# A change to a kernel

A Trainium2 kernel in Tile. Each change is traced through the code before it is run; then its result is given, and at the end why.

## The inputs

From the reference program:

~~~python
D_MODEL = 1024
BATCH = 1
SEQ = 256
DEPTH = 2
GRID_W = 64
CTX_LEN = 256
N_MIXERS = 4
HEAD_DIM = 64
ATTN_SCALE = HEAD_DIM ** -0.5
ROPE_THETA = 10000.0
NORM_EPS = 1e-6
Q_BLOCK = 128
N_MOD = 6
DA_HEADS = D_MODEL // (2 * HEAD_DIM)
NA_HEADS = D_MODEL // HEAD_DIM
NA_ROWS_MAX = 8
NA_COLS = 16
LRU_WIDTH = D_MODEL
LRU_BLOCK = 256
LRU_BLOCKS = LRU_WIDTH // LRU_BLOCK
LRU_CONV = 4
LRU_C = 8.0
GQA_Q_HEADS = D_MODEL // HEAD_DIM
GQA_KV_HEADS = GQA_Q_HEADS // 4
D_FF = 4 * D_MODEL
N_FOX = 6
N_DSA = 5
N_SB = 5
N_IDX_HEADS = 8
IDX_DIM = 64
TOPK_MAX = 256
N_MEM = 256
N_CA_HEADS = 4
CA_HEAD_DIM = 128
D_FF_2 = 2816
N_BRANCH = 3
HALF_STEP = 0.5
FGATE_BIAS_OFFSET = 3.0
FOX_W = N_FOX * HEAD_DIM
DSA_W = N_DSA * HEAD_DIM
SB_W = N_SB * HEAD_DIM
CA_W = N_CA_HEADS * CA_HEAD_DIM
IN_SPLITS = (3 * FOX_W, N_FOX, 3 * DSA_W, N_IDX_HEADS * IDX_DIM, IDX_DIM, N_IDX_HEADS, 3 * SB_W, N_BRANCH * D_MODEL)
_drawn_inputs = setup_inputs
def setup_inputs(seed=0):
    out = dict(first_inputs(seed))
    for name, value in second_inputs(seed + 1).items():
        if name != "x":
            out[name + "_2"] = value
    return out
def setup_inputs(seed=0):
    import zlib
    import numpy as np
    out = dict(_drawn_inputs(seed))
    spreads = {}
    factors = {'norm1_g': 6.374,
     'norm2_g': 3.005,
     'a_q_norm_g': 8.0,
     'a_k_norm_g': 8.0,
     'a_lambda_q1': 4.54,
     'a_lambda_k1': 5.833,
     'a_lambda_q2': 4.504,
     'a_lambda_k2': 5.464,
     'a_subln_g': 5.749,
     'b_q_norm_g': 8.0,
     'b_k_norm_g': 8.0,
     'b_rpb': 8.0,
     'ffn1_norm_2': 4.157,
     'mix_norm_2': 2.883,
     'b_fgate_2': 49.704,
     'ca_norm_2': 8.0,
     'mem_norm_2': 8.0,
     'ffn2_norm_2': 5.457,
     'final_norm_2': 7.895}
    for name, (base, spread) in spreads.items():
        noise = np.random.default_rng([zlib.crc32(name.encode()), seed]).standard_normal(out[name].shape)
        drawn = base * np.exp(spread * noise) if base else spread * noise
        out[name] = jnp.asarray(drawn.astype(out[name].dtype))
    for name, factor in factors.items():
        out[name] = (out[name] * factor).astype(out[name].dtype)
    return out
~~~

## The kernel

This version passes the check below. Parts that the changes do not touch are left out, as marked.

~~~python
import math
from contextlib import ExitStack, contextmanager
import numpy as np
import concourse.bass as bass
import concourse.tile as tile
from concourse import mybir
F32 = mybir.dt.float32
F32R = mybir.dt.float32r
BF16 = mybir.dt.bfloat16
I32 = mybir.dt.int32
AF = mybir.ActivationFunctionType
OP = mybir.AluOpType
# ... lines 13 to 15 left out
D = 1024
KD = D // P
# ... lines 18 to 70 left out
class Nothing:
    def __getattr__(self, _):
# ... lines 73 to 75 left out
    def __getitem__(self, _):
# ... lines 77 to 81 left out
class Stream:
    def __init__(self, net, plan, tag, raw, pre, width, queue):
        self.net, self.plan, self.tag, self.raw, self.pre, self.width = net, plan, tag, raw, pre, width
# ... lines 85 to 91 left out
    def more(self):
        if not self.net.dry:
            while self.loaded < min(self.prepped + self.raw, len(self.plan)):
                self.load(self.loaded)
    def load(self, j):
        raw = self.net.t(self.pool, [P, self.width], F32, self.tag + "raw", bufs=self.raw)
        self.raw_t[j] = raw
        for np_, off, dims, src in self.plan[j][0]:
            dst = raw[0:np_, off:off + int(np.prod(dims))]
# ... lines 101 to 106 left out
    def prep(self, j):
        nc = self.net.nc
        raw = self.raw_t.pop(j)
        hi = self.net.t(self.pool, [P, self.width], F32R, self.tag + "hi", bufs=self.pre)
        lo = self.net.t(self.pool, [P, self.width], F32R, self.tag + "lo", bufs=self.pre)
        for np_, a, b in self.plan[j][1]:
            nc.scalar.activation(hi[0:np_, a:b], raw[0:np_, a:b], AF.Copy)
            nc.vector.tensor_tensor(lo[0:np_, a:b], raw[0:np_, a:b], hi[0:np_, a:b].bitcast(F32), op=OP.subtract)
# ... lines 115 to 140 left out
class Net:
# ... lines 142 to 153 left out
    def t(self, pool, shape, dt, tag, bufs=None):
        ring = self.rings.setdefault((id(pool), tag), [pool, 0, []])
        bufs = bufs or 1
        if len(ring[2]) < bufs:
            self.uid += 1
            ring[2].append(pool.tile(shape, dt, tag=f"{tag}_{len(ring[2])}", name=f"{tag}_{self.uid}"))
# ... lines 160 to 177 left out
    def pool(self, name, **kw):
        return self.tc.tile_pool(name=name, bufs=1, reuse_waits="tile", **kw)
    @contextmanager
    def shifted(self, off):
        if self.dry:
            yield
            return
        p = self.tc.cur_priority
        self.tc.cur_priority = p + off
        yield
        self.tc.cur_priority = p
# ... lines 189 to 197 left out
    def rsqrt(self, y, ms):
# ... lines 199 to 203 left out
        nc.vector.tensor_scalar(y.bitcast(I32), y.bitcast(I32), -1.0, MAGIC, op0=OP.mult, op1=OP.add)
        for _ in range(3):
            if w == 1:
                nc.vector.scalar_tensor_tensor(t, y, y, ms, op0=OP.mult, op1=OP.mult)
                nc.vector.tensor_scalar(t, t, -0.5, 1.5, op0=OP.mult, op1=OP.add)
                nc.vector.tensor_tensor(y, t, y, op=OP.mult)
            else:
                nc.vector.tensor_tensor(t, y, y, op=OP.mult)
                nc.vector.scalar_tensor_tensor(t, t, -0.5, ms, op0=OP.mult, op1=OP.mult)
                nc.vector.scalar_tensor_tensor(y, t, 1.5, y, op0=OP.add, op1=OP.mult)
    def rstd(self, ss, w, n):
        ms = self.sm(w)
        self.nc.vector.tensor_scalar(ms, ss, 1.0 / n, EPS, op0=OP.mult, op1=OP.add)
# ... lines 217 to 219 left out
    def rstd_ln(self, ss, w, n):
# ... lines 221 to 224 left out
        nc.vector.tensor_scalar(ms, ss, 1.0 / n, EPS, op0=OP.mult, op1=OP.add)
        nc.vector.tensor_tensor(t, y, y, op=OP.mult)
        nc.vector.scalar_tensor_tensor(t, t, -0.5, ms, op0=OP.mult, op1=OP.mult)
        nc.vector.scalar_tensor_tensor(y, t, 1.5, y, op0=OP.add, op1=OP.mult)
        return y
    def row_rstd(self, X):
# ... lines 231 to 235 left out
        self.nc.vector.tensor_scalar(ms, ss[:, 0:1], ss[:, 1:2], EPS, op0=OP.add, op1=OP.add)
# ... lines 237 to 242 left out
    def split_cols(self, hi, lo, ps, g, b, n):
# ... lines 244 to 247 left out
        else:
            v = self.t(self.bp, [P, n], F32, "shv", bufs=4)
            nc.scalar.activation(hi, ps, AF.Identity, scale=g, bias=b)
            nc.vector.tensor_scalar(v, ps, g, b, op0=OP.mult, op1=OP.add)
# ... lines 252 to 284 left out
    def proj_tm(self, hT, toks, W, c0, n, evac, nk=KD, hold=False):
        hi, lo = hT
        accs = [self.pa() for _ in toks]
# ... lines 288 to 295 left out
        if hold:
            ws = [self.wk(W, k0, kn, c0, n) for k0, kn in steps]
            for i in range(len(toks)):
# ... lines 299 to 302 left out
                evac(i, accs[i])
                self.tick()
                yield
            return
        for k0, kn in steps:
            w = self.wk(W, k0, kn, c0, n)
            for i in range(len(toks)):
                mms(i, k0, kn, w)
                if i == len(toks) - 1:
                    self.done()
                if k0 + kn == nk:
                    evac(i, accs[i])
                self.tick()
                yield
    def fm(self, hT, t0, nt, W, c0, n, outs, st=None):
        hi, lo = hT
        st = st or self.s
        kper = min(KD, st.width // n)
        first = [i == 0 or outs[i][0] is not outs[i - 1][0] for i in range(len(outs))]
        last = [i == len(outs) - 1 or outs[i][0] is not outs[i + 1][0] for i in range(len(outs))]
        for k0 in range(0, KD, kper):
            whi, wlo = st.wk(W, k0, kper, c0, n)
            for f, (bank, o) in enumerate(outs):
                m = min(P, n - f * P)
                fs = slice(f * P, f * P + m)
                for kk in range(kper):
                    k = k0 + kk
                    self.mm3(bank[0:m, o:o + nt], whi[:, kk, fs], wlo[:, kk, fs], hi[:, k, t0:t0 + nt], lo[:, k, t0:t0 + nt],
                             k == 0 and first[f], k == KD - 1 and last[f])
            st.done()
    def out1024(self, lhs, n, W, f0, accs, first, last, evac=None, nxt=None, tail=4):
        hi, lo = lhs
        def mm(i, h, f, w):
            s = slice(h * 512, (h + 1) * 512)
            self.mm3(accs[i][h], hi[:, f, i * P:(i + 1) * P], lo[:, f, i * P:(i + 1) * P], w[0][:, 0, s], w[1][:, 0, s],
                     first and f == 0, last and f == n - 1)
        tail = tail if last else 0
        for f in range(n - tail):
            w = self.wk(W, f0 + f, 1, 0, D)
            for i in range(2):
                for h in range(2):
                    mm(i, h, f, w)
            self.done()
            self.tick()
            yield
        if not last:
            return
        ws = [(f, self.wk(W, f0 + f, 1, 0, D)) for f in range(n - tail, n)]
        trans = None
        for i in range(2):
            for h in range(2):
                for f, w in ws:
                    mm(i, h, f, w)
                    if i and h:
                        self.done()
                with self.tc.high_priority():
                    evac(i, h)
                if i == 1 and h == 0 and trans:
                    trans()
            trans = nxt(i) if nxt else None
            yield
        self.pending = trans
    def run(self, *gens):
        for gen in gens:
            for _ in gen:
                pass
    def chain(self, *gens):
        for gen in gens:
            yield from gen
    def weave(self, a, b, na=1, nb=1):
        live = [a, b]
        while any(live):
            for x, n in ((0, na), (1, nb)):
                for _ in range(n):
                    if live[x] is not None:
                        try:
# ... lines 379 to 384 stand in the diff
            t()
    def pipe(self, units, stages, lags):
        n = len(units)
        st = [{} for _ in units]
        for i in range(n + max(lags)):
            for s, lag in reversed(list(zip(stages, lags))):
                if 0 <= i - lag < n:
                    s(units[i - lag], st[i - lag])
                    yield
    def tap(self, name, tiles):
        if self.dry or name not in self.taps:
            return
        ap = self.taps[name]
        for i, x in enumerate(tiles):
            self.nc.sync.dma_start(ap[i * P:(i + 1) * P], x)
    def build(self):
        with ExitStack() as es:
            pool = lambda name: es.enter_context(self.pool(name))
            self.const = pool("const")
            self.small = pool("small")
            self.work = pool("work")
            wpool = pool("wpool")
            ps = es.enter_context(self.tc.tile_pool(name="psum", bufs=1, space=PSUM))
            self.banks = [self.t(ps, [P, 512], F32, f"bank{i}") for i in range(8)]
            self.split_banks()
            self.dram = es.enter_context(self.tc.tile_pool(name="dr", bufs=1, space=bass.MemoryType.DRAM))
            self.setup(wpool)
            right = ExitStack()
            with self.pool("blk1") as bp:
                self.block1(bp, right)
            with self.pool("blk2") as bp:
                self.block2(bp)
            self.finish()
            right.close()
    def setup(self, wpool):
        nc, A = self.nc, self.A
        tl = lambda shape, tag, dt=F32: self.t(self.const, shape, dt, tag)
        cst = tl([P, C_END], "cst")
        self.cc = lambda o, n: cst[:, o:o + n]
        self.cst = cst
        self.ident = self.cc(C_ID, P)
        self.gcol = tl([P, 112], "gcol")
        self.cs = tl([P, KD, 4], "cs", F32R)
        self.cv = tl([P, 2, KD], "cv")
        self.rc, self.rs = tl([P, 2, 64], "rc"), tl([P, 2, 64], "rs")
        with self.pool("setup") as ph:
            crow = self.t(ph, [16, P], F32, "crow")
            nc.scalar.dma_start(crow[0:8], A["c"].rearrange("o (k p) -> (o k) p", p=P))
            nc.scalar.dma_start(crow[8:16], A["c_ctx"].rearrange("(k p) -> k p", p=P))
            nc.scalar.dma_start(cst, A["shape_constants"])
            self.s.start(wpool)
            pi = self.t(ph, [P, 2], I32, "pi")
            for i in range(2):
                nc.gpsimd.dma_start(pi[:, i:i + 1], A["positions_2"][:, i * P:(i + 1) * P].rearrange("o p -> p o"))
            grow = self.t(ph, [112, P], F32, "grow")
            for i, g in enumerate(GAINS):
                nc.gpsimd.dma_start(grow[i * 16:(i + 1) * 16], A[g].rearrange("l (k p) -> (l k) p", p=P))
            crs = self.t(ph, [16, P], F32, "crs")
            nc.scalar.activation(crs, crow, AF.Silu)
            ps = self.pb()
            nc.tensor.matmul(ps[:, 0:16], crs, self.ident[0:16, 0:16], start=True, stop=True)
            nc.vector.tensor_copy(self.cv, ps[:, 0:16].rearrange("p (w k) -> p w k", w=2))
            for w in range(2):
                src = self.cv[:, w]
                nc.scalar.activation(self.cs[:, :, w], src, AF.Copy)
                nc.vector.tensor_tensor(self.cs[:, :, 2 + w], src, self.cs[:, :, w].bitcast(F32), op=OP.subtract)
            ps = self.pb()
            nc.tensor.matmul(ps[:, 0:112], grow, self.ident[0:112, 0:112], start=True, stop=True)
            nc.vector.tensor_copy(self.gcol, ps[:, 0:112])
            self.rope_tables(ph, pi)
    def gain(self, name, l):
        base = GAINS.index(name) * 16 + l * 8
        return lambda k: self.gcol[:, base + k:base + k + 1]
    def mod_row(self, ph, l, js):
        nc, A = self.nc, self.A
        for h in range(2):
            for j in js:
                M = self.t(ph, [5, 512], F32, "mrow", bufs=2)
                nc.gpsimd.dma_start(M[4:5, :], A["b_mod"][l:l + 1, j * D + h * 512:j * D + (h + 1) * 512])
                ps = self.pf()
                for k0 in range(0, KD, 2):
                    whi, wlo = self.wk(A["w_mod"][l], k0, 2, j * D + h * 512, 512)
                    for kk in range(2):
                        k = k0 + kk
                        nc.tensor.matmul(ps[0:4, :], self.cs[:, k, :], whi[:, kk], start=k == 0, stop=False)
                        nc.tensor.matmul(ps[0:4, :], self.cs[:, k, :], wlo[:, kk], start=False, stop=k == KD - 1)
                    self.done()
                    yield
                nc.vector.tensor_copy(M[0:4, :], ps[0:4, :])
                ps = self.pf()
                for k in range(4):
                    nc.tensor.matmul(ps[:, 2 * k:2 * k + 2], M[:, k * P:(k + 1) * P], self.cst[0:5, C_SELT:C_SELT + 2],
                                     start=True, stop=True)
                self.mod_out(l, j, ps, h * 4, 4)
    def mod_out(self, l, j, ps, k0, nk):
        dst = self.mod[l, j][:, 2 * k0:2 * (k0 + nk)]
        if j not in (1, 4):
            self.nc.vector.tensor_copy(dst, ps[:, 0:2 * nk])
        else:
            base = (0 if j == 1 else 16) + l * 8 + k0
            v = lambda x, w: x.rearrange("p (k w) -> p k w", w=2)[:, :, w]
            for w in range(2):
                self.nc.vector.scalar_tensor_tensor(v(dst, w), v(ps[:, 0:2 * nk], w), 1.0, self.gcol[:, base:base + nk],
                                                    op0=OP.add, op1=OP.mult)
    def mod_sums(self, l, j, ws):
        nc, A = self.nc, self.A
        accs = []
        for w in ws:
            acc = self.t(self.mp, [P, D], F32, "macc", bufs=2)
            nc.gpsimd.memset(acc, 0.0)
            nc.gpsimd.dma_start(acc[0:1, :], A["b_mod"][l:l + 1, j * D:(j + 1) * D])
            accs.append(acc)
        for k in range(KD):
            raw = self.t(self.mp, [P, D], F32, "mraw", bufs=2)
            nc.gpsimd.dma_start(raw, A["w_mod"][l][k * P:(k + 1) * P, j * D:(j + 1) * D])
# ... lines 500 to 507 stand in the diff
                for k in range(KD):
# ... lines 509 to 514 stand in the diff
            for h in range(2):
                ps = self.pb()
                for k in range(4):
                    c = 2 * (4 * h + k) + w
                    self.nc.tensor.matmul(ps[:, k * P:(k + 1) * P], self.mod[l, j][:, c:c + 1].to_broadcast([P, P])
                                          if not self.dry else 0, self.ident, start=True, stop=True)
                self.nc.scalar.activation(self.gate[w][:, h * 512:(h + 1) * 512], ps, AF.Copy)
    def modc(self, l, j, w):
        return lambda k: self.mod[l, j][:, 2 * k + w:2 * k + w + 1]
    def block1(self, bp, right):
        nc, A = self.nc, self.A
        self.bp = bp
        tl = lambda shape, tag, dt=F32: self.t(bp, shape, dt, tag)
        self.mod = {(l, j): tl([P, 16], f"mod{l}{j}") for l in range(2) for j in range(6)}
        hgs = ["a_q_norm_g", "a_k_norm_g", "b_q_norm_g", "b_k_norm_g"]
        hgc = tl([P, 5], "hgc")
        for i, g in enumerate(hgs):
            for s in range(2):
                nc.gpsimd.dma_start(hgc[s * 64:(s + 1) * 64, i:i + 1], A[g].rearrange("o d -> d o"))
        nc.gpsimd.dma_start(hgc[:, 4:5], A["a_subln_g"].rearrange("o d -> d o"))
        self.hgc = hgc
        self.hgs = tl([P, 5], "hgs")
        for i, s in enumerate((0.125, 1.0, 0.125, 1.0, 1.0 - LAM_INIT)):
            nc.vector.tensor_scalar(self.hgs[:, i:i + 1], hgc[:, i:i + 1], s, None, op0=OP.mult)
        self.layer0(right)
    def bias_scratch(self):
        rp = self.A["b_rpb"]
        self.scr = self.t(self.dram, [16, 7, 64, P], F32, "rpbx")
        if not self.dry:
            for h in range(16):
                self.nc.gpsimd.dma_start(self.scr[h], bass.AP(tensor=rp.tensor, offset=rp.offset + (h * 15 + 4) * 31 - 48,
                                                              ap=[[31, 7], [0, 64], [1, P]]))
    def hT_tiles(self, pool, n):
        return (self.t(pool, [P, KD, n], F32R, "hThi"), self.t(pool, [P, KD, n], F32R, "hTlo"))
    def qk_group(self, ph, i, acc, dst, dsel, col, tabs, ticks):
        nc = self.nc
        sq = self.t(ph, [P, 512], F32, "sq", bufs=1)
        qs = self.t(ph, [P, 512], F32, "qs", bufs=3)
        nc.scalar.activation(sq, acc, AF.Square)
        nc.scalar.activation(qs, acc, AF.Copy)
        ss = self.sm(8)
        g3 = lambda x: x.rearrange("p (g d) -> p g d", d=64)
        nc.vector.tensor_reduce(ss, g3(sq), axis=AX, op=OP.add)
        r = self.rstd_ln(ss, 8, 64)
        nc.vector.tensor_tensor(g3(qs), g3(qs), r[:, :, None].to_broadcast([P, 8, 64]) if not self.dry else 0, op=OP.mult)
        if tabs is not None:
            C, S = tabs
            t1 = self.t(ph, [P, 512], F32, "rt", bufs=1)
            g4 = lambda x: x.rearrange("p (g i w) -> p g i w", w=2, i=32)
            bc = lambda x: x[:, None, :].to_broadcast([P, 8, x.shape[-1]]) if not self.dry else 0
            for w in range(2):
                nc.vector.tensor_tensor(g4(t1)[:, :, :, w], g4(qs)[:, :, :, 1 - w],
                                        bc(S.rearrange("p (i w) -> p i w", w=2)[:, :, w]), op=OP.mult)
            nc.vector.tensor_tensor(g3(qs), g3(qs), bc(C), op=OP.mult)
            nc.vector.tensor_tensor(qs, qs, t1, op=OP.add)
        def trans():
            ps = self.pb()
            for j in range(4):
                nc.tensor.transpose(ps[:, j * P:(j + 1) * P], qs[:, j * P:(j + 1) * P], self.ident)
            src = ps.rearrange("p (j t) -> p j t", j=4)
            nc.scalar.activation(dst[:, dsel, i * P:(i + 1) * P], src, AF.Copy, scale=1.0 if col is None else col)
        self.defer(ticks, trans)
    def residual(self, X, acc, gate, h):
        s = slice(h * 512, (h + 1) * 512)
        self.nc.vector.tensor_tensor(acc, acc, gate[:, s], op=OP.mult)
        self.nc.vector.tensor_tensor(X[:, s], X[:, s], acc, op=OP.add)
    def layer0(self, right):
        nc, A = self.nc, self.A
        cc = self.cc
        toks = [0, P, 2 * P, 3 * P]
        src = [A["x"][0, 0:P, :], A["x"][0, P:T, :], A["ctx"][0, 0:P, :], A["ctx"][0, P:T, :]]
        md = lambda l, a, b, i: (self.modc(l, a, i // 2), self.modc(l, b, i // 2))
        with self.pool("l0h") as hp:
            hT = self.hT_tiles(hp, 512)
            with self.pool("l0x") as ph:
                x = [self.t(ph, [P, D], F32, f"x0{i}") for i in range(4)]
                def load_x():
                    for i in range(4):
                        nc.sync.dma_start(x[i], src[i])
                if self.dry:
                    load_x()
                else:
                    self.s.hooks.setdefault(self.RAW + 4, []).append(load_x)
                self.run(self.mod_row(ph, 0, (0, 1)))
                trans = [self.norm_tile(x[i], *md(0, 1, 0, i), hT, toks[i]) for i in range(4)]
                for t in trans:
                    t()
            with self.pool("l0a") as ap_:
                qT = self.t(ap_, [P, 8, 512], F32, "qT")
                kT = self.t(ap_, [P, 8, 512], F32, "kT")
                v = self.t(ap_, [P, 4, D], F32, "v")
                nlam = self.t(ap_, [P, 1], F32, "nlam")
                W = A["a_w_qkv"][0]
                with self.pool("l0q") as ph:
                    rows = self.t(ph, [P, 6, 64], F32, "rows")
                    for i, g in enumerate(["a_q_norm_g", "a_k_norm_g", "a_lambda_q1", "a_lambda_k1", "a_lambda_q2",
                                           "a_lambda_k2"]):
                        nc.gpsimd.dma_start(rows[:, i, :], A[g].to_broadcast([P, 64]))
                    tabs = {}
                    for w, s in ((0, 0.125), (1, 1.0)):
                        for tt in range(2):
                            C = self.t(ph, [P, 64], F32, f"tc{w}{tt}")
                            S = self.t(ph, [P, 64], F32, f"ts{w}{tt}")
                            nc.vector.scalar_tensor_tensor(C, cc(C_COS + tt * 64, 64), s, rows[:, w, :], op0=OP.mult,
                                                           op1=OP.mult)
                            pr = lambda x: x.rearrange("p (i w) -> p i w", w=2)
                            for e in range(2):
                                nc.vector.scalar_tensor_tensor(
                                    pr(S)[:, :, e], pr(cc(C_SIN + tt * 64, 64))[:, :, e], s,
                                    pr(rows[:, w, :])[:, :, 1 - e], op0=OP.mult, op1=OP.mult)
                            tabs[w, tt] = (C, S)
                    lt = self.t(ph, [P, 512], F32, "rt")[:, 0:64]
                    le = self.sm(2)
                    for e in range(2):
                        nc.vector.scalar_tensor_tensor(lt, rows[:, 2 + 2 * e, :], 1.0, rows[:, 3 + 2 * e, :], op0=OP.mult,
                                                       op1=OP.mult, accum_out=le[:, e:e + 1])
                    nc.scalar.activation(le, le, AF.Exp)
                    nc.vector.scalar_tensor_tensor(nlam, le[:, 1:2], -LAM_INIT, le[:, 0:1], op0=OP.add, op1=OP.subtract)
                    def group(w, g, **kw):
                        if w == 2:
                            def evac(i, acc):
                                nc.scalar.activation(v[:, i, g * 512:(g + 1) * 512], acc, AF.Copy)
                        else:
                            def evac(i, acc):
                                lat = i < 2
                                self.qk_group(ph, i, acc, (qT, kT)[w], slice(4 * g, 4 * g + 4),
                                              None if lat else (self.hgs if w == 0 else self.hgc)[:, w:w + 1],
                                              tabs[w, i] if lat else None, 2)
                        return self.proj_tm(hT, toks, W, w * D + g * 512, 512, evac, **kw)
                    self.run(group(0, 0, hold=True), group(1, 0), group(2, 0))
                    self.flush()
                    later_o = []
                    att = self.diff_attention(ph, qT, kT, v, nlam, hT, range(4), later_o, self.pb)
                    self.weave(self.chain(group(0, 1), group(1, 1), group(2, 1)), att, 1, 2)
                    self.flush()
                    for fn in later_o:
                        fn()
                    self.weave(self.diff_attention(ph, qT, kT, v, nlam, hT, range(4, 8), None, self.pa),
                               self.mod_row(ph, 0, (2, 3, 4)), 3, 1)
            xp = right.enter_context(self.pool("xres", side="right"))
            self.X = [self.t(xp, [P, D], F32, f"x{i}") for i in range(2)]
            self.xc_pool = self.pool("xcres", side="right")
# ... lines 657 to 669 stand in the diff
                self.gates(gp, 0, 2, (0, 1))
                def evac(h):
                    def f(i, acc):
                        self.residual(X4[i], acc, self.gate[i // 2], h)
                        if h:
                            t = self.norm_tile(X4[i], *md(0, 4, 3, i), hT, toks[i])
                            self.defer(2, t)
                    return f
                self.run(self.proj_tm(hT, toks, A["a_w_o"][0], 0, 512, evac(0)))
# ... lines 679 to 686 stand in the diff
                        ps = [self.pb() for _ in range(2)]
# ... lines 688 to 693 stand in the diff
                        def mms(i, q, w):
                            for kk in range(2):
                                f = q * 2 + kk
                                self.mm3(accs[i], hid[0][:, f, i * P:(i + 1) * P], hid[1][:, f, i * P:(i + 1) * P],
                                         w[0][:, kk], w[1][:, kk], f == 0, f == 7)
                        if not lastb:
                            for q in range(4):
                                w = self.wk(A["w_mlp2"][0], b * 8 + q * 2, 2, h * 512, 512)
                                for i in range(4):
                                    mms(i, q, w)
# ... lines 704 to 710 stand in the diff
                                    mms(i, q, ws[q])
                                    if i == 3:
                                        self.done()
                                with self.tc.high_priority():
                                    self.residual(X4[i], accs[i], self.gate[i // 2], h)
                                self.tick()
                                self.defer(1, self.norm_tile(X4[i], *md(1, 1, 0, i), hT, toks[i]))
            self.tap("l0", X4)
            mp.close()
            self.layer1(hT)
    def relu2(self, ph, hid, f, ps, n):
        nc = self.nc
        r = self.t(ph, [P, n], F32, "mr", bufs=2)
        s = self.t(ph, [P, n], F32, "ms", bufs=2)
        nc.scalar.activation(r, ps[:, 0:n], AF.Relu)
        nc.scalar.activation(s, r, AF.Square)
        nc.vector.tensor_copy(hid[0][:, f, :], s)
        nc.vector.tensor_tensor(hid[1][:, f, :], s, hid[0][:, f, :].bitcast(F32), op=OP.subtract)
    def diff_attention(self, ph, qT, kT, v, nlam, oT, heads, later, bank):
        nc = self.nc
        units = [(qt, h) for qt in range(4) for h in heads]
        o_t = {}
        def A_(u, st):
            qt, h = u
            k0, nk = (0, 512) if qt < 2 else (256, 256)
            st["nk"], st["k0"] = nk, k0
            p = self.t(ph, [P, 2, 512], F32, "p", bufs=2)
            mx, sums = self.sm(2), self.sm(2)
            S = [bank() for _ in range(2)]
            for m in range(2):
                r = slice(m * 64, (m + 1) * 64)
                nc.tensor.matmul(S[m][:, 0:nk], qT[r, h, qt * P:(qt + 1) * P], kT[r, h, k0:k0 + nk], start=True, stop=True)
            for m in range(2):
                nc.vector.tensor_reduce(mx[:, m:m + 1], S[m][:, 0:nk], axis=AX, op=OP.max, negate=True)
                nc.scalar.activation(p[:, m, 0:nk], S[m][:, 0:nk], AF.Exp, bias=mx[:, m:m + 1], accum_out=sums[:, m:m + 1])
            inv, c = self.sm(2), self.sm()
            nc.vector.reciprocal(inv, sums)
            nc.vector.scalar_tensor_tensor(c, inv[:, 1:2], nlam, sums[:, 0:1], op0=OP.mult, op1=OP.mult)
            nc.vector.scalar_tensor_tensor(p[:, 0, 0:nk], p[:, 1, 0:nk], c, p[:, 0, 0:nk], op0=OP.mult, op1=OP.add)
            st["p"], st["r"] = p, inv[:, 0:1]
        def B_(u, st):
            nk = st["nk"]
            ps = self.pb()
            for c in range(nk // P):
                nc.tensor.transpose(ps[:, c * P:(c + 1) * P], st["p"][:, 0, c * P:(c + 1) * P], self.ident)
            pT = self.t(ph, [P, 512], F32, "pT", bufs=2)
            nc.scalar.activation(pT[:, 0:nk], ps[:, 0:nk], AF.Copy)
            st["pT"] = pT
        def C_(u, st):
            qt, h = u
            ps = self.pb()
            n = st["nk"] // P
            for c in range(n):
                nc.tensor.matmul(ps[:, 0:P], st["pT"][:, c * P:(c + 1) * P], v[:, st["k0"] // P + c, h * P:(h + 1) * P],
                                 start=c == 0, stop=c == n - 1)
            if h % 4 == 0:
                o_t[0] = (self.t(ph, [P, 512], F32, "o", bufs=4), self.sm(4))
            o, ss = o_t[0]
            st["o"] = o
            j = h % 4
            junk = self.t(ph, [P, P], BF16, "oj")
            nc.scalar.activation(junk, ps[:, 0:P], AF.Square, scale=st["r"], accum_out=ss[:, j:j + 1])
            nc.scalar.activation(o[:, j * P:(j + 1) * P], ps[:, 0:P], AF.Copy, scale=st["r"])
            if j == 3:
                r = self.rstd_ln(ss, 4, P)
                o3 = o.rearrange("p (h e) -> p h e", e=P)
                nc.vector.tensor_tensor(o3, o3, r[:, :, None].to_broadcast([P, 4, P]) if not self.dry else 0, op=OP.mult)
        def D_(u, st):
            qt, h = u
            if h % 4 != 3:
                return
            def go():
                ps = self.pb()
                for j in range(4):
                    nc.tensor.transpose(ps[:, j * P:(j + 1) * P], st["o"][:, j * P:(j + 1) * P], self.ident)
                s3 = ps.rearrange("p (j t) -> p j t", j=4)
# ... lines 787 to 793 left out
    def layer1(self, hT):
# ... lines 795 to 798 left out
        with self.pool("l1o") as op_:
            oT = (self.t(op_, [P, KD, 256], F32R, "o1hi"), self.t(op_, [P, KD, 256], F32R, "o1lo"))
            with self.pool("l1a") as ap_:
# ... lines 802 to 804 left out
                W = A["b_w_qkv"][0]
                with ExitStack() as es:
                    pe = es.enter_context(self.pool("l1e"))
                    def group(w, g, **kw):
                        if w == 2:
                            def evac(i, acc):
                                nc.scalar.activation(v[:, i, g * 512:(g + 1) * 512], acc, AF.Copy)
                        else:
                            def evac(i, acc):
                                self.qk_group(pe, i, acc, (qT, kT)[w], slice(4 * g, 4 * g + 4),
                                              (self.hgs if w == 0 else self.hgc)[:, 2 + w:3 + w], None, 2)
                        return self.proj_tm(hT, toks if w else toks[:2], W, w * D + g * 512, 512, evac, **kw)
                    self.run(group(1, 0, hold=True))
                    self.xc_pool.__exit__(None, None, None)
                    ph = es.enter_context(self.pool("l1q"))
                    self.run(group(0, 0), group(2, 0))
                    self.flush()
                    self.weave(self.chain(group(1, 1), group(0, 1), group(2, 1)),
                               self.nb_attention(ph, qT, kT, v, oT, range(8)), 1, 1)
                    self.flush()
                    accs = [[self.pa(), None] for _ in range(2)]
                    self.split_banks(b=[2, 3, 4, 5, 6])
                    Wo = A["b_w_o"][0]
                    def wo(i, h, k, w):
                        for kk in range(2):
                            t = slice(i * P, (i + 1) * P)
                            self.mm3(accs[i][h], oT[0][:, k + kk, t], oT[1][:, k + kk, t], w[0][:, kk], w[1][:, kk],
                                     k + kk == 0, k + kk == KD - 1)
                    def wo_part(h, k0):
                        for k in (k0, k0 + 2):
                            w = self.wk(Wo, k, 2, h * 512, 512)
                            for i in range(2):
# ... lines 837 to 839 left out
                                yield
                    self.weave(self.nb_attention(ph, qT, kT, v, oT, range(8, 16)), wo_part(0, 0), 2, 1)
            self.split_banks(a=[2, 3, 0, 1])
            with self.pool("l1g") as gp:
                self.gates(gp, 1, 2, (0,))
                for i in range(2):
                    accs[i][1] = self.pa()
                self.run(wo_part(1, 0))
# ... lines 848 to 862 left out
        with self.pool("l1m") as ph:
            self.gates(ph, 1, 5, (0,))
            hid = (self.t(ph, [P, 16, 256], F32R, "hidh"), self.t(ph, [P, 16, 256], F32R, "hidl"))
            accs = [[self.pa() for _ in range(2)] for _ in range(2)]
            for b in range(2):
# ... lines 868 to 872 left out
                self.run(self.out1024(hid, 16, A["w_mlp2"][1], b * 16, accs, b == 0, b == 1, lambda i, h: self.residual(
                    X[i], accs[i][h], self.gate[0], h)))
        self.tap("l1", X)
    def nb_attention(self, ph, qT, kT, v, oT, heads):
# ... lines 877 to 880 left out
        def load_bias(h):
# ... lines 882 to 887 left out
            for q in range(2):
                nc.gpsimd.tensor_tensor(b[:, q], b[:, q], self.cc(C_COL, 256), op=OP.add)
            bias_t[h] = b
        def A_(u, st):
# ... lines 892 to 899 left out
            nc.vector.tensor_tensor(S[:, 0:256], S[:, 0:256], bias_t[h][:, qt], op=OP.add)
# ... lines 901 to 930 left out
    def block2(self, bp):
# ... lines 932 to 942 left out
        for l in range(2):
            with self.pool("mem", side="right") as ph:
                with self.shifted(1000):
# ... lines 946 to 957 left out
    def rope_tables(self, ph, pi):
# ... lines 959 to 969 left out
        for n in range(8):
# ... lines 971 to 973 left out
            nc.vector.scalar_tensor_tensor(ang, kf, -part, ang, op0=OP.mult, op1=OP.add)
# ... lines 975 to 982 left out
    def mem_kv(self, ph, l):
# ... lines 984 to 996 left out
        hTm = (self.t(ph, [P, KD, 256], F32R, "hmhi"), self.t(ph, [P, KD, 256], F32R, "hmlo"))
        hi, lo = hTm
        g = self.gain("mem_norm_2", l)
        for k2 in range(KD // 2):
# ... lines 1001 to 1009 left out
        W = A["ca_w_kv_2"][l]
# ... lines 1011 to 1014 left out
        for c in range(2):
            ps = self.pf()
            for k0 in range(0, KD, 2):
                whi, wlo = st.wk(W, k0, 2, 512 + c * 256, 256)
                for i in range(2):
                    for kk in range(2):
                        k = k0 + kk
                        self.mm3(ps[:, i * 256:(i + 1) * 256], hi[:, k, i * P:(i + 1) * P], lo[:, k, i * P:(i + 1) * P],
                                 whi[:, kk], wlo[:, kk], k == 0 and i == 0, k == KD - 1 and i == 1)
                st.done()
            nc.scalar.activation(self.vm[:, :, c * 256:(c + 1) * 256], ps.rearrange("p (i c) -> p i c", i=2), AF.Copy)
    def ffn(self, Wgu, Wd, nxt):
# ... lines 1027 to 1029 left out
        with self.pool("ffn") as ph:
# ... lines 1031 to 1043 left out
            accs = [[self.pa() for _ in range(2)] for _ in range(2)]
            def evac(i, h):
                x = self.X[i][:, h * 512:(h + 1) * 512]
                nc.vector.scalar_tensor_tensor(x, accs[i][h], 0.5, x, op0=OP.mult, op1=OP.add)
            self.run(self.out1024(hid, n, Wd, 0, accs, True, True, evac, nxt))
    def add_x(self, accs):
        def evac(i, h):
            x = self.X[i][:, h * 512:(h + 1) * 512]
            self.nc.vector.tensor_tensor(x, x, accs[i][h], op=OP.add)
        return evac
    def gates_gen(self, hT, W, tg):
        for g in range(6):
            yield from self.proj_tm(hT, [0, P], W, O_GATE + g * 512, 512, lambda i, acc: self.nc.scalar.activation(
                tg[:, i, g * 512:(g + 1) * 512], acc, AF.Tanh, scale=0.5))
    def mixer(self, l, nxt):
        nc, A = self.nc, self.A
        hT = self.hT2
        W = A["w_in_2"][l]
# ... lines 1062 to 1065 left out
        with self.pool("mixo") as op_:
            oT = [(self.t(op_, [P, 3, 256], F32R, f"oh{b}"), self.t(op_, [P, 3, 256], F32R, f"ol{b}")) for b in range(3)]
            with self.pool("mixa") as ap_:
# ... lines 1069 to 1077 left out
                with self.pool("mixq") as ph:
# ... lines 1079 to 1082 left out
                    def to(dst, b, n):
                        return lambda i, acc: nc.scalar.activation(dst[:, i, b:b + n], acc[:, 0:n], AF.Copy)
                    for b in range(2):
                        self.run(self.proj_tm(hT, [0, P], W, O_DSA + b * 480, 480, to(rd, b * 480, 480), hold=b == 0))
                    for b in range(2):
                        self.run(self.proj_tm(hT, [0, P], W, O_IDX + b * 292, 292, to(ri, b * 292, 292)))
                    def rope(i, src, n, o):
# ... lines 1090 to 1096 left out
                        nc.vector.tensor_tensor(y, y, t, op=OP.add)
# ... lines 1098 to 1119 left out
                    def fv(i, acc):
                        nc.scalar.activation(vf[:, i, :], acc[:, 0:384], AF.Copy)
                        nc.vector.tensor_tensor(lf[:, i, :], acc[:, 384:390], bf, op=OP.add)
                    self.run(self.proj_tm(hT, [0, P], W, O_FOX + 768, 390, fv))
                    self.run(self.proj_tm(hT, [0, P], W, O_SB + 640, 320, to(vs, 0, 320)))
# ... lines 1125 to 1136 left out
                    hi, lo = self.s.get([(P, o * 512, (KD, 64), W[:, O_SB + b:O_SB + b + 64].rearrange("(k p) c -> p k c", p=P))
                                       for o, b in ((0, 256), (1, 576))], [(P, 0, 1024)])
                    ps = self.pb()
                    for o, (dst, s) in enumerate(((qs, 0.125), (ks, 1.0))):
                        v = lambda x: x[:, o * 512:(o + 1) * 512].rearrange("p (k c) -> p k c", k=KD)
                        for k in range(KD):
                            self.mm3(ps[0:64, o * 256:o * 256 + 256], v(hi)[:, k], v(lo)[:, k], hT[0][:, k], hT[1][:, k],
                                     k == 0, k == KD - 1)
# ... lines 1145 to 1149 left out
                gates = self.gates_gen(hT, W, tg)
                with self.pool("mixs") as ph:
                    self.weave(self.mix_attention(ph, qf, kf, vf, lf, qs, ks, vs, qd, kd, vd, qi, ki, wi, oT), gates, 1, 1)
            with self.pool("mixm") as ph:
# ... lines 1154 to 1162 left out
                for h in range(2):
                    cs = slice(h * 512, (h + 1) * 512)
                    for b in range(3):
                        accs = [self.pa() for _ in range(2)]
# ... lines 1167 to 1175 left out
                        for i in range(2):
                            acc = accs[i]
                            for k0, n, r, (hi, lo) in parts:
                                for kk in range(n):
# ... lines 1180 to 1182 left out
                                    self.mm3(acc, oT[b][0][r, k, ts_], oT[b][1][r, k, ts_], hi[r, ws_], lo[r, ws_],
# ... lines 1184 to 1187 left out
                            if b == 0:
                                nc.vector.scalar_tensor_tensor(m[i][:, cs], g, 1.0, acc, op0=OP.add, op1=OP.mult)
                            else:
                                t = self.t(ph, [P, 512], F32, "mt", bufs=2)
                                nc.vector.scalar_tensor_tensor(t, g, 1.0, acc, op0=OP.add, op1=OP.mult)
                                nc.vector.tensor_tensor(m[i][:, cs], m[i][:, cs], t, op=OP.add)
# ... lines 1194 to 1197 left out
                accs = [[self.pa() for _ in range(2)] for _ in range(2)]
                out = self.out1024(hT, KD, A["w_out_2"][l], 0, accs, True, True, self.add_x(accs), nxt)
                for _ in range(2):
                    next(out)
                self.flush()
                merged(1, 1)
                self.run(out)
    def mix_attention(self, ph, qf, kf, vf, lf, qs, ks, vs, qd, kd, vd, qi, ki, wi, oT):
# ... lines 1206 to 1270 left out
        def foxA(u, st):
# ... lines 1272 to 1276 left out
            nc.vector.tensor_tensor(x, cb[:, 0:384], caus, op=OP.add)
            S = qk2(qf, kf, h)
            for i, s in enumerate((slice(0, P), slice(P, 384))):
                nc.vector.scalar_tensor_tensor(x[:, s], S[:, s], c[:, i, h:h + 1], x[:, s], op0=OP.add, op1=OP.add)
            softmax2(x, st)
        def dsaA(u, st):
# ... lines 1283 to 1285 left out
            nc.vector.tensor_tensor(x, S[:, 0:384], sel, op=OP.add)
# ... lines 1287 to 1304 left out
        def sbB(u, st):
# ... lines 1306 to 1311 left out
            nc.vector.tensor_tensor(lb, lb, ps[:, 0:384], op=OP.add)
# ... lines 1313 to 1317 left out
        def idxA(u, st):
# ... lines 1319 to 1321 left out
            for h0 in range(0, 8, 4):
                Ss = [self.pb() for _ in range(2)]
# ... lines 1324 to 1328 left out
                for e in range(2):
                    rl = self.t(ph, [P, 512], F32, "rl", bufs=1)
                    nc.scalar.activation(rl[:, 0:2 * nk], Ss[e][:, 0:2 * nk], AF.Relu)
                    for n in range(2):
# ... lines 1333 to 1337 left out
                        else:
                            nc.vector.scalar_tensor_tensor(score[:, o], y, w, score[:, o], op0=OP.mult, op1=OP.add)
# ... lines 1340 to 1342 left out
            nc.vector.tensor_tensor(score[:, d], score[:, d], low, op=OP.add)
        def topk(u, st):
# ... lines 1345 to 1347 left out
            for _ in range(2):
                nc.vector.max(out=m8, in_=score[:, o])
                nc.vector.match_replace(out=score[:, o], in_to_replace=m8, in_values=score[:, o], imm_value=TAKEN)
        def selA(u, st):
            nc.vector.tensor_scalar(sel, score, TAKEN, None, op0=OP.is_equal)
            nc.vector.tensor_scalar(sel, sel, -NEG, NEG, op0=OP.mult, op1=OP.add)
            nc.vector.tensor_tensor(sel, sel, caus, op=OP.add)
# ... lines 1355 to 1358 left out
        tops = [("top", i) for i in (0, 1) for _ in range(4)]
# ... lines 1360 to 1372 left out
    def cross(self, l, nxt):
# ... lines 1374 to 1376 left out
        with self.pool("ca") as ph:
# ... lines 1378 to 1413 left out
            st = [{} for _ in range(4)]
# ... lines 1415 to 1424 left out
            accs = [[self.pa() for _ in range(2)] for _ in range(2)]
            first = self.out1024((oT[0][:, 0:2], oT[1][:, 0:2]), 2, A["ca_w_o_2"][l], 0, accs, True, False)
            B_(2, st[2])
            next(first)
            B_(3, st[3])
            next(first)
            for h in range(2, 4):
                C_(h, st[h])
            self.run(first)
            self.run(self.out1024((oT[0][:, 2:4], oT[1][:, 2:4]), 2, A["ca_w_o_2"][l], 2, accs, False, True,
# ... lines 1435 to 1473 left out
~~~

## The check

Each version is built for the chip and then run in the instruction-level simulator with its race detector on. The run must end, and the outputs must be finite and agree with the reference within bounds. A version can fail by a data race, a semaphore race, a deadlock, NaN or inf, wrong values, a read of memory that it has not written, or a refusal by the build. The simulator fills memory that was never written with NaN and refuses most reads of bytes that still belong to an earlier tile. Tile gives a tile its slot at its first write; tiles of one tag take their slots in the order in which the code first writes them, while other ready work may be reordered; a deadlock over slots is found when the kernel is built.

## Change 1, to the kernel above

~~~diff
--- before.py
+++ after.py
@@ -379,6 +379,9 @@
                             next(live[x])
                         except StopIteration:
                             live[x] = None
+    def behind(self, n):
+        for _ in range(n):
+            next(self.back, None)
     def settle(self):
         t, self.pending = self.pending, None
         if t:
@@ -500,8 +503,12 @@
             for h in range(2):
                 s = slice(h * 512, (h + 1) * 512)
                 for w, acc in zip(ws, accs):
-                    nc.vector.scalar_tensor_tensor(acc[:, s], raw[:, s], self.cv[:, w, k:k + 1], acc[:, s], op0=OP.mult,
-                                                   op1=OP.add)
+                    ins = nc.vector.scalar_tensor_tensor(acc[:, s], raw[:, s], self.cv[:, w, k:k + 1], acc[:, s],
+                                                         op0=OP.mult, op1=OP.add)
+                    if not (h or w):
+                        self.tc.keep_in_program_order(ins)
+            if k < KD - 1:
+                yield
         with self.tc.high_priority():
             ps = self.pf()
             for w in range(2):
@@ -509,6 +516,7 @@
                     nc.tensor.matmul(ps[:, 2 * k + w:2 * k + w + 1], accs[w % len(accs)][:, k * P:(k + 1) * P],
                                      self.cc(C_ONE, 1), start=True, stop=True)
             self.mod_out(l, j, ps, 0, KD)
+        yield
     def gates(self, pool, l, j, ws):
         self.gate = [self.t(pool, [P, D], F32, f"gate{w}") for w in ws]
         for w in ws:
@@ -657,13 +665,6 @@
             xcp = self.xc_pool.__enter__()
             self.Xc = [self.t(xcp, [P, D], F32, f"xc{i}") for i in range(2)]
             X4 = self.X + self.Xc
-            mp = ExitStack()
-            self.mp = mp.enter_context(self.pool("modp"))
-            with self.shifted(500):
-                self.mod_sums(0, 5, (0, 1))
-            for j in range(6):
-                with self.shifted(1000 + 500 * j):
-                    self.mod_sums(1, j, (0, 1) if j < 2 else (0,))
             for i in range(4):
                 nc.sync.dma_start(X4[i], src[i])
             with self.pool("gates") as gp:
@@ -679,8 +680,11 @@
                 self.run(self.proj_tm(hT, toks, A["a_w_o"][0], 512, 512, evac(1), hold=True))
                 self.tap("l0a", X4)
             self.flush()
+            mp = ExitStack()
+            self.mp = mp.enter_context(self.pool("modp"))
+            self.back = self.chain(self.mod_sums(0, 5, (0, 1)),
+                                   *[self.mod_sums(1, j, (0, 1) if j < 2 else (0,)) for j in range(6)])
             with self.pool("l0m") as ph:
-                self.gates(ph, 0, 5, (0, 1))
                 hid = (self.t(ph, [P, 8, 512], F32R, "hidh"), self.t(ph, [P, 8, 512], F32R, "hidl"))
                 for b in range(4):
                     for p_ in range(4):
@@ -688,6 +692,9 @@
                         self.fm(hT, 0, 512, A["w_mlp1"][0], (b * 8 + p_ * 2) * P, 256, [(x, 0) for x in ps])
                         for f in range(2):
                             self.relu2(ph, hid, p_ * 2 + f, ps[f], 512)
+                        self.behind(2 if b == 0 else 3)
+                    if b == 0:
+                        self.gates(ph, 0, 5, (0, 1))
                     for h in range(2):
                         accs = [self.pa() for _ in range(4)]
                         lastb = b == 3 and h == 1
@@ -704,7 +711,9 @@
                                     if q == 3:
                                         self.residual(X4[i], accs[i], self.gate[i // 2], h)
                                 self.done()
+                            self.behind(2)
                         else:
+                            self.run(self.back)
                             ws = [self.wk(A["w_mlp2"][0], b * 8 + q * 2, 2, h * 512, 512) for q in range(4)]
                             for i in range(4):
                                 for q in range(4):
~~~

### Trace

1. The diff, in order.
 - Hunk 1 adds `behind(n)`, which calls `next(self.back, None)` n times. It touches no memory.
 - Hunk 2, in `mod_sums`: the result of the VectorE accumulate is kept and passed, for h = 0 and w = 0, to `self.tc.keep_in_program_order`. There is a `yield` after each k below 7. It touches `macc`, `mraw`, `cv`.
 - Hunk 3 adds a final `yield` after the `high_priority` block, making `mod_sums` a generator of one `pf` bank use each.
 - Hunk 4 removes the early `modp` pool and the seven direct calls with their `shifted` priorities.
 - Hunk 5 opens `modp` after `self.flush()`, chains the seven generators as `self.back`, and removes `self.gates(ph, 0, 5, (0, 1))` from the head of `l0m`.
 - Hunk 6 adds `self.behind(2 if b == 0 else 3)` per p_ trip and runs `gates` after the four trips of b = 0.
 - Hunk 7 adds `self.behind(2)` in the ordinary branch and `self.run(self.back)` in the last branch.

2. Steps per generator. With KD = 8, `if k < KD - 1: yield` yields for k = 0..6, which is 7. The eighth `next` runs k = 7, the 16 column matmuls, `mod_out`, and stops at the last `yield`. So one generator completes its writes on its 8th `next`. The chain holds 1 + 6 = 7 generators, hence 56 useful steps. The ninth call resumes past the last yield and begins the next generator with its memset, bias DMA and k = 0.

3. Is `mod[0,5]` written before `gates` reads it? In b = 0 the calls are 2 after each of p_ = 0, 1, 2, 3, giving 2, 4, 6, 8. The 8th includes `self.mod_out(l, j, ps, 0, KD)` for (0,5). `gates` follows under `if b == 0:`, after the p_ loop. Its read `self.mod[l, j][:, c:c + 1]` with c from 0 to 15 meets a tile whose 16 columns were written by that call, since j = 5 is not in (1, 4) and takes `dst = self.mod[l, j][:, 2 * k0:2 * (k0 + nk)]` = columns 0:16. The margin is exactly zero steps, but the count is right.

4. Is `self.gate` for the MLP filled before its use? The first reader is `self.residual(X4[i], accs[i], self.gate[i // 2], h)` in the h loop of b = 0, after `gates`. The p_ trips use `fm`, `relu2` and `behind`, none of which reads `gate`. The earlier attention gates lie in pool `gates`, closed by then; its readers are the `evac` residuals, run immediately by `proj_tm`, and the deferred norm functions do not read `gate` in the printed line. The rebinding of `self.gate` therefore reaches no late reader.

5. The rest of the count. `self.behind(2)` stands one level outside `self.done()`, level with `for q`, so it runs once per h, not once per q. After b = 0: 8 + 4 = 12. After b = 1: 12 + 12 + 4 = 28. After b = 2: 44. At b = 3, four p_ trips add 12, giving 56: everything is emitted. The first call of the h = 0 `behind(2)` ends the chain and the second meets the ended chain; `next(self.back, None)` returns None rather than raising. At h = 1 `self.run(self.back)` iterates an ended generator and does nothing. Had any remained, it would have drained them.

6. Readers of `mod[1, j]`. The first are in `self.norm_tile(X4[i], *md(1, 1, 0, i), ...)`, in the last branch, after `self.run(self.back)`. For j = 0 and 1 both w values are computed, so i = 2, 3 with w = 1 are served. The gates of layer 1 use j = 2 and 5 with w = 0. For those `accs[w % len(accs)]` has length 1 and both columns come from acc 0, as before. Values hold.

7. Does `mp` remain valid while the generators are suspended? `self.mp` is set just before the chain; the generator bodies evaluate `self.mp` lazily at the first `next`, after the assignment. `mp.close()` stands after `l0m` and after the last step. `l0m` is opened inside `modp` and closed before it, so nesting is last-in first-out. `xres` and `xcres` are on the right side and already open.

8. Space. `modp` holds 2 `macc` and 2 `mraw` of 4 KiB, 16 KiB per partition. It coexisted with `l0m` before, with the same `gate0`, `gate1`, `hid`, `mr`, `ms`. During `gates` and the `a_w_o` projection it is now absent. The peak in `l0m` has the same members, so no growth arises. The `gate` tiles now come after `hidh` and `hidl` under their own tags; the sum is unaffected.

9. Rings of `macc` and `mraw`. Could two live generators share an acc? `chain` uses `yield from`, so (1,0) begins only after (0,5) has emitted its matmuls. `macc` with bufs = 2 serves two accs for ws = (0, 1). For single-w generators the ring alternates, and reuse comes after earlier readers in program order, with tracked dependencies. `mraw` alternates by k: k = 2 reuses the k = 0 tile after its accumulates. The bias DMA after the memset writes overlapping row 0, a write after write through tracked tiles, so the issuing queue waits on a semaphore. Tile generates that wait.

10. PSUM. `ps = self.pf()` is taken and evacuated without a yield in between. The split of banks is left out. Even if `pf` shared a bank with others, where do the steps land? After a p_ trip, both `fm` banks have been read by `relu2` and no `pa` group is open. After an h trip all four accs have reached f = 7 and `residual` has run. In the last branch `run(self.back)` precedes the first matmul. So no accumulation group is open at any step, and the rule in the Trainium skill's PSUM page that a second `first_mm` clears another group's bits in the same bank is not met in program order. The open-group overlap in `mod_row` under `weave` already needs `pf` disjoint from `pa` and `pb`, so high-priority reordering does not mix them either.

11. Can `keep_in_program_order` close a cycle? The body of the call is left out. By its name it orders one VectorE instruction among its neighbours. Around it stand the `relu2` copy and subtract, and the `residual` of the ordinary branch. Data edges, slot edges of these rings and such an order edge all run from earlier to later code. In b = 0, p_ = 0 the accumulate waits on `mraw` from the gpsimd queue, whose DMA depends on `modp` space released by closed pools. No edge points to later code. The removed `shifted` blocks restored priority themselves and leave nothing behind.

12. Dry run. `nc` calls yield a stand-in object; `ins` is one, and `self.tc.high_priority()` is already used without a dry guard, so attribute access on `self.tc` is served there. The streamed weights `wk` are not used in `mod_sums` or `gates`, so the plan order and the `hooks` index do not move. `self.back` is rebuilt in each pass.

13. The yields are outside `with self.tc.high_priority():`, so no priority change leaks into `fm` or `relu2`. Operands are the same as before: SBUF fp32 inputs with a `[P, 1]` scalar, and one PSUM input in `mod_out`. Any other caller of `mod_sums` would now do nothing, but none is printed.

14. Forecast. No fault followed. The riskiest new access is the read of `mod[0,5]` by `gates` after exactly 8 steps, closed by `self.behind(2 if b == 0 else 3)` over four trips together with the last step running `mod_out` before its yield. The remaining doubt is the unseen ordering call. A pass is expected.

Verdict before the run: it passes the check (chance of passing: 88 in 100).

### Result

The version passed the check.

## Why change 1 passed

A near version read memory that it had not written, or went out of bounds:

~~~text
RuntimeError: Attempt to read data for sbuf tensor mod05_33_155 (id: 30) accessed memory that's potentially conflicting with
  - crow_15_89 (line 159, 
~~~

From that version to this one:

~~~diff
--- before.py
+++ after.py
@@ -686,5 +686,4 @@
                                    *[self.mod_sums(1, j, (0, 1) if j < 2 else (0,)) for j in range(6)])
             with self.pool("l0m") as ph:
-                self.gates(ph, 0, 5, (0, 1))
                 hid = (self.t(ph, [P, 8, 512], F32R, "hidh"), self.t(ph, [P, 8, 512], F32R, "hidl"))
                 for b in range(4):
@@ -695,4 +694,6 @@
                             self.relu2(ph, hid, p_ * 2 + f, ps[f], 512)
                         self.behind(2 if b == 0 else 3)
+                    if b == 0:
+                        self.gates(ph, 0, 5, (0, 1))
                     for h in range(2):
                         accs = [self.pa() for _ in range(4)]
~~~

The easiest break is the read of `mod[0,5]` in `gates`. Once `mod_sums` yields, `self.chain(...)` writes nothing until `behind` advances it. The first generator needs eight `next` calls: k = 0 to 6 stop at the inner `yield`, and the eighth runs k = 7, the column matmuls and `self.mod_out(l, j, ps, 0, KD)`. Four trips of `self.behind(2 if b == 0 else 3)` at b = 0 give exactly eight, and `if b == 0: self.gates(ph, 0, 5, (0, 1))` comes after them, before the first `residual` in `l0m`.

The near version called `gates` at the head of `l0m`, after zero steps. Its matmul operand `self.mod[l, j][:, c:c + 1]` had no written bytes. The message names `mod05` and says the read may conflict with `crow`, a tile of the closed `setup` pool. The deciding rule comes from the message and the checker's terms: most reads of bytes that still belong to an earlier tile are refused, and this matmul operand's read was. The unchanged kernel was protected by calling `self.mod_sums(0, 5, (0, 1))` directly, ahead of the read.

The layer 1 vectors are covered too: 12, 28, 44 and then 56 steps finish all seven generators, and `self.run(self.back)` stands before `md(1, 1, 0, i)`.

The trace in hindsight. The forecast was right. Steps 2 and 3 decided it by counting eight calls against the eight that `mod_out` needs; step 5's 56 = 7 × 8 recounts correctly. Step 11 rested on the name of `keep_in_program_order`, whose body is not printed, and step 12 assumed its dry-run behaviour; step 10 inferred the disjointness of `pf` from other code. The result settles that the ordering call builds without deadlock and that no bank fault was met on the simulated schedule. It does not settle other schedules or the chip, both not run.

To carry over. When a producer becomes a generator advanced in steps, count the `next` calls that run before each reader and compare them with the call on which the write is emitted.
